# A change to a kernel

A Trainium2 kernel in raw Bass for eight cores. Each change is traced through the code before it is run; then its result is given, and at the end why.

## The inputs

From the reference program:

~~~python
D_MODEL = 2048
BATCH = 4
SEQ = 4096
DEPTH = 2
GRID_W = 64
CTX_LEN = 256
HEAD_DIM = 128
AXIS_DIM = HEAD_DIM // 2
ATT_Q_HEADS = 12
ATT_KV_HEADS = 4
ATT_GROUPS = ATT_Q_HEADS // ATT_KV_HEADS
ATT_WIDTH = ATT_Q_HEADS * HEAD_DIM
KV_WIDTH = ATT_KV_HEADS * HEAD_DIM
AUX_WIDTH = D_MODEL - ATT_WIDTH
AUX_GROUPS = 4
AUX_GROUP_DIM = AUX_WIDTH // AUX_GROUPS
CONV_WIDTH = 3
POOL_WINDOWS = (2, 4, 8, 16)
WINDOW = 128
Q_BLOCK = 128
BAND = Q_BLOCK + 2 * WINDOW
ROPE_THETA = 10000.0
FFN_HIDDEN = -(-8 * D_MODEL // (3 * 256)) * 256
N_MOD = 6
EPS = 1e-6
NEG_INF = -1e30
ATT_SCALE = HEAD_DIM ** -0.5
IN_WIDTHS_AB = (ATT_WIDTH, KV_WIDTH, KV_WIDTH, AUX_WIDTH, AUX_WIDTH, AUX_WIDTH)
IN_WIDTHS_CD = (ATT_WIDTH, KV_WIDTH, KV_WIDTH, AUX_WIDTH)
kernel_name = "hybrid_prefix_dit_block"
def setup_inputs(seed: int = 0) -> dict:
    key = jax.random.key(seed)
    keys = iter(jax.random.split(key, 64))
    f32 = jnp.float32
    def nrm(shape, scale):
        return jax.random.normal(next(keys), shape, f32) * scale
    def gain(n):
        return jnp.ones((n,), f32) + nrm((n,), 0.02)
    d_in_ab = sum(IN_WIDTHS_AB)
    d_in_cd = sum(IN_WIDTHS_CD)
    inp = {}
    inp['x'] = nrm((BATCH, SEQ, D_MODEL), 1.0)
    inp['c'] = nrm((BATCH, D_MODEL), 1.0)
    inp['ctx'] = nrm((BATCH, CTX_LEN, D_MODEL), 1.0)
    inp['c_ctx'] = nrm((D_MODEL,), 1.0)
    inp['l0_norm1_g'] = gain(D_MODEL)
    inp['l0_w_mod'] = nrm((D_MODEL, N_MOD * D_MODEL), 0.5 * D_MODEL ** -0.5)
    inp['l0_b_mod'] = nrm((N_MOD * D_MODEL,), 0.02)
    inp['l0_w_in'] = nrm((D_MODEL, d_in_ab), D_MODEL ** -0.5)
    inp['l0_q_norm_g'] = gain(HEAD_DIM)
    inp['l0_k_norm_g'] = gain(HEAD_DIM)
    inp['l0_conv_w'] = nrm((CONV_WIDTH, AUX_WIDTH), CONV_WIDTH ** -0.5)
    inp['l0_w_out'] = nrm((D_MODEL, D_MODEL), D_MODEL ** -0.5)
    inp['l0_norm2_g'] = gain(D_MODEL)
    inp['l0_w_gate'] = nrm((D_MODEL, FFN_HIDDEN), D_MODEL ** -0.5)
    inp['l0_w_up'] = nrm((D_MODEL, FFN_HIDDEN), D_MODEL ** -0.5)
    inp['l0_w_down'] = nrm((FFN_HIDDEN, D_MODEL), FFN_HIDDEN ** -0.5)
    inp['l1_norm1_g'] = gain(D_MODEL)
    inp['l1_w_mod'] = nrm((D_MODEL, N_MOD * D_MODEL), 0.5 * D_MODEL ** -0.5)
    inp['l1_b_mod'] = nrm((N_MOD * D_MODEL,), 0.02)
    inp['l1_w_in'] = nrm((D_MODEL, d_in_cd), D_MODEL ** -0.5)
    inp['l1_q_norm_g'] = gain(HEAD_DIM)
    inp['l1_k_norm_g'] = gain(HEAD_DIM)
    inp['l1_sink'] = nrm((ATT_Q_HEADS,), 0.5)
    inp['l1_pool_w'] = nrm((AUX_GROUPS, AUX_GROUP_DIM, AUX_GROUP_DIM), AUX_GROUP_DIM ** -0.5)
    inp['l1_pool_scale'] = gain(AUX_WIDTH)
    inp['l1_w_out'] = nrm((D_MODEL, D_MODEL), D_MODEL ** -0.5)
    inp['l1_norm2_g'] = gain(D_MODEL)
    inp['l1_w_gate'] = nrm((D_MODEL, FFN_HIDDEN), D_MODEL ** -0.5)
    inp['l1_w_up'] = nrm((D_MODEL, FFN_HIDDEN), D_MODEL ** -0.5)
    inp['l1_w_down'] = nrm((FFN_HIDDEN, D_MODEL), FFN_HIDDEN ** -0.5)
    inp['final_norm_g'] = gain(D_MODEL)
    return inp
~~~

## The kernel

This version passes the check below. Parts that the changes do not touch are left out, as marked.

~~~python
# ... lines 1 to 3 stand in the diff
import concourse.mybir as mybir
from concourse.bass_utils import run_bass_kernel_spmd
F32 = mybir.dt.float32
BF16 = mybir.dt.bfloat16
AF = mybir.ActivationFunctionType
ALU = mybir.AluOpType
D = 2048
KD = 16
S = 4096
LC = 256
HD = 128
NQH = 12
NKV = 4
FF = 5632
EPS = 1e-6
ATT_SCALE = HD ** -0.5
NOWN = 2176
NT = NOWN + LC
NALL = S + LC
NKT = NALL // 128
XBLK = [(0, 512), (512, 512), (1024, 512), (1536, 512), (2048, 384),
        (2432, 512), (2944, 512), (3456, 512), (3968, 384)]
XPAD = [512, 512, 512, 512, 388, 512, 512, 512, 384]
QBLK = XBLK[:5]
# ... lines 28 to 37 left out
V_CONV = _o + 16
# ... lines 39 to 41 left out
V_SEL = _o + 76
# ... lines 43 to 49 left out
class Slot:
    __slots__ = ("name", "w", "rs", "const", "lo", "hi", "over", "wt", "ws")
    def __init__(self, name):
# ... lines 53 to 56 left out
        self.lo = self.hi = None
        self.over = []
        self.wt = -1
        self.ws = None
class Sched:
    def __init__(self, nc):
        self.nc = nc
        self.q = {e: [] for e in ("pe", "act", "dve", "pool", "sp")}
# ... lines 65 to 72 left out
    def _wait(self, eng, tok):
# ... lines 74 to 79 left out
        if self.waited[eng].get(k, 0) >= val:
# ... lines 81 to 83 left out
    def _deps(self, eng, reads, writes):
        for s in reads:
            for o in s.over:
                assert o.wt <= s.wt, ("stale read", s.name, o.name)
            self._wait(eng, s.w)
            if s.ws:
                for tok in s.ws.values():
                    self._wait(eng, tok)
        for s in writes:
            if s.ws is not None:
# ... lines 94 to 98 left out
    def _mark(self, tok, reads, writes):
# ... lines 100 to 104 left out
        for s in writes:
            if s.ws is not None:
                s.ws[id(sem)] = tok
# ... lines 108 to 111 left out
    def late(self, q, out, in_, key, reads, writes, n=24):
        if not self.plan:
            self.held.append((self.nop + n, (q, out, in_, key, reads, writes)))
# ... lines 115 to 131 left out
    def op(self, eng, fn, reads=(), writes=()):
        if self.plan:
            return
        self.nop += 1
        self._flush(reads, writes)
        self._deps(eng, reads, writes)
        self.ecnt[eng] += 1
        tok = (self.esem[eng], self.ecnt[eng])
        self.q[eng].append(("op", fn, self.esem[eng]))
        self._mark(tok, reads, writes)
    def dma(self, q, out, in_, key, reads=(), writes=()):
# ... lines 143 to 146 left out
    def _dma(self, q, out, in_, key, reads=(), writes=()):
        if key not in self.dsem:
            self.dsem[key] = [self.nc.alloc_semaphore("ds_" + key), 0]
# ... lines 150 to 156 left out
    def finish(self):
        while self.held:
            self._dma(*self.held.popleft()[1])
        for o in self.esem:
            if self.ecnt[o] > 0:
                self._wait("sp", (self.esem[o], self.ecnt[o]))
        for ent in self.dsem.values():
            if ent[1]:
                self._wait("sp", (ent[0], ent[1]))
# ... lines 166 to 192 left out
class Side:
# ... lines 194 to 196 left out
    def add(self, gen):
        self.q.append(gen)
# ... lines 199 to 206 left out
    def drain(self):
        while self.step():
            pass
    def weave(self, main, rate, start=0.0):
        self.credit = -start
        for w in main:
            self.credit += rate * (1.0 if w is None else w)
# ... lines 214 to 219 left out
def build_program():
    nc = bass.Bass("TRN2", target_bir_lowering=False)
    sc = Sched(nc)
# ... lines 223 to 237 left out
    waux = din("w_aux", [4, 6, 128, 1024])
# ... lines 239 to 244 left out
    aux_d = dscr("aux", [4, 128, NT], BF16)
    u_d = dscr("ud", [128, 17, 512], BF16)
    hT_d = dscr("hT", [KD, 128, NT], F32)
    hn_d = dscr("hn", [KD, 128, NT], BF16)
    xn_d = dscr("xn1", [KD, 128, NT], BF16)
# ... lines 250 to 253 left out
    class Region:
        def __init__(self, at):
            self.at = at
        def take(self, name, words, parts=1):
            at = self.at
            self.at += words * parts
            assert self.at <= ARENA, (name, self.at)
            ss = []
            for i in range(parts):
                s = Slot(f"{name}{i}")
                s.lo, s.hi = at + i * words, at + (i + 1) * words
                for o in slots:
                    if o.lo < s.hi and s.lo < o.hi:
                        s.over.append(o)
                        o.over.append(s)
                ss.append(s)
            slots.extend(ss)
            return arena[:, at:at + words * parts], ss
    def bf(ap):
        return ap.bitcast(BF16)
    def v3(ap, a):
        return ap.rearrange("p (a b) -> p a b", a=a)
    R = Region(0)
    cb, (s_cb,) = R.take("cb", NCB // 2)
    cb = bf(cb)
    vecs, (s_vecs,) = R.take("vecs", NV)
    dvc, (s_dvc,) = R.take("dvc", 36)
    dvm, s_dvm = R.take("dvm", 32, 12)
    scvp, (s_scvp,) = R.take("scvp", 256)
    scvp = v3(bf(scvp), 16)
    mst, (s_mst,) = R.take("mst", 512)
    one32, (s_one32,) = R.take("one32", 128)
    NRING = 3
    ringa, s_ring = R.take("ring", 4096, NRING)
    ring = [bf(ringa[:, 4096 * i:4096 * (i + 1)]) for i in range(NRING)]
    s_quad = [[[[Slot(f"quad{i}{w}{a}{b}") for b in range(2)] for a in range(2)] for w in range(2)]
              for i in range(NRING)]
    BASE = R.at
    R = Region(BASE)
    xnA, s_xnA = [], []
    for b in range(5):
        a, (s_,) = R.take(f"xnA{b}", 16 * XPAD[b] // 2)
        xnA.append(v3(bf(a), 16))
        s_xnA.append(s_)
    p1 = R.at
    XG, s_XG = R.take("XG", 1024, 9)
    XG = [XG[:, 1024 * i:1024 * (i + 1)] for i in range(9)]
    p2 = R.at
    R2 = Region(p1)
    csA, s_csA = R2.take("csA", NT, 2)
    p3 = R2.at
    zb, (s_zall,) = R2.take("zb", 2440)
    gcS, s_gcS = R2.take("gcS", 512, 2)
# ... lines 307 to 312 stand in the diff
            a, s = R.take(pre + nm, w, k)
            o[nm] = [a[:, w * i:w * (i + 1)] for i in range(k)]
            if h:
                o[nm] = [bf(x) for x in o[nm]]
            o["s_" + nm] = s
        return o
    RA = Region(p2)
    TA = tset(RA, (("ko", 2, 256, 1), ("vb", 2, 256, 1), ("rs", 1, 512, 0), ("ta", 2, 512, 0), ("sqn", 5, 256, 1),
                   ("cs1", 4, 512, 0), ("tr", 1, 512, 0), ("tk", 2, 512, 0), ("t5", 1, 512, 0), ("sqh", 2, 256, 1),
                   ("kn", 2, 256, 1)))
    TX = tset(Region(p2 + 1024), (("tr", 1, 512, 0), ("tk", 1, 512, 0), ("ko", 2, 256, 1), ("kn", 1, 256, 1)), "x")
    TQ = {k: TA[k] + TX.get(k, []) for k in TA}
    TK = dict(TA, tk=TA["tk"] + [mst], s_tk=TA["s_tk"] + [s_mst])
    SQ = [list(TA["sqn"]), list(TA["s_sqn"])]
    at_ta = p2 + 256 * 4 + 512
    for i in range(4):
        a, s = Region(at_ta + 256 * i).take(f"sqx{i}", 256)
        SQ[0].append(bf(a))
        SQ[1] += s
    assert s[0].hi == at_ta + 1024 and TA["s_ta"][0].lo == at_ta and TA["s_ta"][1].hi == at_ta + 1024
    def place(off, name, words, parts=1, half=False):
        a, s = Region(BASE + off).take(name, words, parts)
        o = [a[:, words * i:words * (i + 1)] for i in range(parts)]
        return ([bf(x) for x in o] if half else o), s
    assert p1 - BASE == 19488 and p3 - BASE == 24352 and p2 - BASE == 28704
# ... lines 338 to 341 left out
    for i, off in ((0, 29216), (1, 4352)):
        a, s_qa[i] = Region(BASE + off).take(f"qa{i}_", 256, 16)
        qa[i] = v3(bf(a), 16)
    hnst, s_hnst = place(8448, "hnst", 1024, 2, True)
    hnst = [v3(x, 4) for x in hnst]
    a, s_Xb = Region(BASE + 10496).take("Xb", 512, 16)
    Xb = v3(a, 16)
    TBs = tset(Region(BASE + 24352), (("tA", 2, 512, 0), ("rs", 1, 512, 0), ("ta", 2, 512, 0), ("sq", 2, 512, 0),
# ... lines 350 to 355 left out
    a, s_Pw = Region(BASE + 33312).take("Pw", 256, 10)
    Pw = [bf(a[:, 1280 * i:1280 * (i + 1)]) for i in range(2)]
# ... lines 358 to 371 left out
    class FSet:
        def __init__(self, pre, T, hn, X, aT, S, tmp, hb, sqf):
            self.T, H = T, T // 2
            self.H = H
            def many(nm, w, offs, half=False):
                o, ss = [], []
                for i, off in enumerate(offs):
                    (x,), (y,) = place(off, f"{pre}{nm}{i}_", w, 1, half)
# ... lines 380 to 444 left out
    banks = [pairs[i // 2][:, (i % 2) * 512:(i % 2 + 1) * 512] for i in range(8)]
    s_bank = [Slot(f"bank{i}") for i in range(8)]
    s_dram = {}
    def sd(name):
        if name not in s_dram:
            s_dram[name] = Slot("d_" + name)
            s_dram[name].ws = {}
        return s_dram[name]
    class WStream:
# ... lines 454 to 473 left out
        def take(self, src, reads=()):
            if sc.plan:
                self.items.append((src, reads))
                return 0
            u = self.used
            self.used += 1
            self.pump()
            assert u < self.loaded, "ring too short for what is held"
            return self.slot.pop(u)
        def release(self, i):
            if sc.plan:
                return
            self.free.append(i)
            self.pump()
    ws = WStream()
    def w16(u, n=512):
        return ring[u][:, 0:16 * n].rearrange("p (k n) -> p k n", k=16)
    ones = cb[:, C_ONES:C_ONES + 128]
    rotm = cb[:, C_ROT:C_ROT + 128]
    def vcol(c, n=1):
        return vecs[:, c:c + n]
# ... lines 495 to 502 left out
    def mm(e, out, lhsT, rhs, start, stop):
        return e.matmul(out, lhsT=lhsT, rhs=rhs, start=start, stop=stop)
    def mod_gen(l, p, bk=7):
        for t in range(4):
            u = ws.take(W[l]["mod"][4 * p + t])
            wt = w16(u)
            wb = banks[bk]
            def f1(e, wt=wt, wb=wb):
                for kk in range(4):
                    for g in range(4):
                        k = 4 * kk + g
                        ins = mm(e, wb[32 * g:32 * g + 32, :], scvp[:, k, :], wt[:, k, :], kk == 0, kk == 3)
# ... lines 515 to 520 left out
            def f2(e, wb=wb):
                for cc in range(4):
                    ins = mm(e, wb[:, 2 * cc:2 * cc + 2], mst[:, 128 * cc:128 * cc + 128], vcol(V_SEL, 2), True, True)
# ... lines 524 to 569 left out
        for (lo, hi, j) in segs:
# ... lines 571 to 573 left out
    def apply2(l, pb_, c, segs, ta, s_ta, dst, s_dst, eng="act"):
        for (lo, hi, j) in segs:
# ... lines 576 to 619 left out
    def head_item(u, cc, T, src, s_src, c0, n, gcol, cs, s_cs, store, first=False, last=False, wsrc=None, post=None):
# ... lines 621 to 627 left out
        ko, s_ko = ix(T, "ko", h)
        t5, s_t5 = ix(T, "t5", h)
        def proj():
            pbk.append(next_bank())
            pb = pbk[0]
            if first:
                u[0] = ws.take(wsrc)
            wt = w16(u[0])
            def f(e):
                for k in range(KD):
                    ins = mm(e, banks[pb][:, 0:n], wt[:, k, cc * 128:cc * 128 + 128], src[:, k, c0:c0 + n],
                             k == 0, k == KD - 1)
                return ins
# ... lines 641 to 643 left out
        def s1():
            pb = pbk[0]
# ... lines 646 to 656 left out
        def s2b():
            pb = pbk[0]
# ... lines 659 to 679 left out
    def tok_item(u, T, src, s_src, c0, store, first=False, last=False, wsrc=None, post=None):
        v = vcount[0]
        vcount[0] += 1
        bk = []
        vb, s_vb = ix(T, "vb", v)
        def proj():
# ... lines 686 to 688 left out
            wt = w16(u[0])
            def f(e):
                for k in range(KD):
                    ins = mm(e, banks[bk[0]][:, :], src[:, k, c0:c0 + 128], wt[:, k, :], k == 0, k == KD - 1)
                return ins
# ... lines 694 to 721 left out
    def norm0_gen(i):
# ... lines 723 to 733 left out
        if i == 0:
            for c in range(KD):
                src, ss = xc(c)
                apply1(0, 1, c, segs0(b), src, ss, TA["rs"][0], TA["s_rs"][0], src, ss)
            for t in range(4):
                yield
                for c in range(4 * t, 4 * t + 4):
                    apply2(0, 0, c, segs0(b), *xc(c), xnA[tgt][:, c, :], s_xnA[tgt])
# ... lines 742 to 745 left out
        for c in range(KD + 1):
            if c < KD:
                src, ss = xc(c)
                apply1(0, 1, c, segs0(b), src, ss, TA["rs"][0], TA["s_rs"][0], *ix(TA, "ta", c))
            if c > 0:
                apply2(0, 0, c - 1, segs0(b), *ix(TA, "ta", c - 1), xnA[tgt][:, c - 1, :], s_xnA[tgt])
# ... lines 752 to 756 left out
    def load_csA():
        for t in range(2):
            sc.dma("sp", csA[:, NT * t:NT * (t + 1)], rope[t, :, 0:NT], key=f"csA{t}", writes=[s_csA[t]])
    def stage_a0(side):
# ... lines 761 to 776 left out
        for i, b in enumerate(order0):
            a, n = XBLK[b]
            tgt = i if b > 4 else b
            def pre(i=i):
                side.drain()
# ... lines 782 to 788 left out
            for h in range(NKV):
                it = head_item(uk, h, TK, xnA[tgt], [s_xnA[tgt]], 0, n, DC_QG + 1,
                               (cs[0][:, 0:n], cs[1][:, 0:n]), s_cs,
                               (kT_d[0][h, :, a:a + n], sd(f"kT0_{h}_{b}")),
# ... lines 793 to 798 left out
            for t in range(nt):
                vi.append(tok_item(uv, TA, xnA[tgt], [s_xnA[tgt]], t * 128, vstore(0, a // 128 + t),
# ... lines 801 to 803 left out
        side.drain()
        items = []
        for t in range(3):
            u = [0]
            for hh in range(4):
                for b in range(5):
                    a, n = QBLK[b]
                    h = 4 * t + hh
                    items.append(head_item(u, hh, TQ, xnA[b], [s_xnA[b]], 0, n, DC_QG,
                                           (csA[:, a:a + n], csA[:, NT + a:NT + a + n]), s_csA,
                                           (q_d[0][h, :, a:a + n], sd(f"q0_{b}")),
                                           first=(hh == 0 and b == 0), last=(hh == 3 and b == 4),
                                           wsrc=W[0]["win"][t]))
        nq = len(items)
        conv_items(items)
        for t in range(4):
            def keep(t=t):
                u = ws.take(W[1]["wout"][t])
                sc.dma("sp", wo_d[t], ring[u], key="wo1", reads=[s_ring[u]], writes=[sd(f"wo{t}")])
                ws.release(u)
            items[(12, 32, 52, nq + 7)[t]]["pre"] = keep
        items[nq + 6]["pre"] = lambda: stage_b0(side, 0)
# ... lines 826 to 838 stand in the diff
                    u[0] = ws.take(waux[c])
                    if c == 0:
                        sc.op("dve", lambda e: e.memset(zb[:, :], 0.0), writes=[s_zall])
                wt = w16(u[0], 384)
                o = (1, 2, 0)[which - 1] * 128 if which else 0
                def g(e):
                    for k in range(KD):
                        ins = mm(e, banks[bk[0]][:, 0:n], wt[:, k, o:o + 128], xnA[b][:, k, 0:n], k == 0, k == KD - 1)
                    return ins
                sc.op("pe", g, reads=[s_ring[u[0]], s_xnA[b]], writes=[s_bank[bk[0]]])
                if last:
# ... lines 850 to 856 stand in the diff
                gi = b % 2
                def A1():
                    sc.op("act", lambda e: e.activation(out=gcS[gi][:, 0:n], in_=banks[bk[0]][:, 0:n], func=AF.Copy),
                          reads=[s_bank[bk[0]]], writes=[s_gcS[gi]])
                items.append(dict(proj=f, s1=A1))
                f2, bk2, n2 = aproj(c, 2, b, False, False)
                def A2():
                    for (lo, hi, zc) in zcols(b):
                        sc.op("dve", lambda e, lo=lo, hi=hi, zc=zc: e.tensor_tensor(
                            out=zb[:, zc:zc + hi - lo], in0=banks[bk2[0]][:, lo:hi], in1=gcS[gi][:, lo:hi], op=ALU.mult),
# ... lines 867 to 899 stand in the diff
        i = 0
        while i < len(flat):
            g = [flat[i]]
            if gs == 2 and i + 1 < len(flat) and units[flat[i + 1][0]]["N"] == units[flat[i][0]]["N"]:
                g.append(flat[i + 1])
            groups.append(g)
            i += len(g)
        NG = len(groups)
        LA = len(S) // gs - 1
        LP = 1 if gs == 2 else 2
        first_g, last_g = {}, {}
        for gi, g in enumerate(groups):
            for ui, ti in g:
                first_g.setdefault(ui, gi)
                last_g[ui] = gi
# ... lines 915 to 922 left out
        cnt = [0, 0, 0]
        def nxt(k, bufs, sl):
            b = cnt[k] % len(bufs)
            cnt[k] += 1
# ... lines 927 to 968 left out
        def qk(gi):
            for k, (ui, ti) in enumerate(groups[gi]):
                un = units[ui]
                n = un["N"]
                out = banks[sb(gi, k)][:, 0:n]
                if un.get("a"):
                    out = out.rearrange("p (a b) -> p a b", a=un["a"])
                sc.op("pe", lambda e, un=un, ti=ti, out=out: mm(e, out, un["tiles"][ti][0], un["q"], True, True),
                      reads=un["kvs"] + un["qs"], writes=[s_bank[sb(gi, k)]])
# ... lines 978 to 994 left out
        def pv(gi):
            for k, (ui, ti) in enumerate(groups[gi]):
                un = units[ui]
                n = un["N"]
                ob = O[ui % 2]
                sc.op("pe", lambda e, un=un, ti=ti, k=k, n=n, ob=ob: mm(
                    e, banks[ob][:, 0:n], un["tiles"][ti][1], P(gi, k, n), ti == 0, ti == len(un["tiles"]) - 1),
                    reads=un["kvs"] + [s_P[gi % 4]], writes=[s_bank[ob]])
# ... lines 1003 to 1011 left out
        def fin(ui):
            un = units[ui]
# ... lines 1014 to 1037 left out
        for ui, un in enumerate(units):
# ... lines 1039 to 1064 left out
    def band_gen(units, S, O, DB):
        NU, LA = len(units), len(S) - 1
        def qk(si):
            un = units[si // 5]
            bk = S[si % len(S)]
            def f(e):
                for (k, lo, hi) in un["qk"][si % 5]:
                    ins = mm(e, banks[bk][:, lo:hi], k, un["q"][:, lo:hi], True, True)
                return ins
# ... lines 1074 to 1102 left out
        def pv(h, j):
            un = units[h]
# ... lines 1105 to 1107 left out
            def f(e):
                for (v, lo, hi) in un["pv"][k]:
                    ins = e.matmul(banks[ob][:, lo:hi], lhsT=v, rhs=p[:, lo:hi], start=j == 0, stop=j == 4,
                                   skip_group_check=True)
                return ins
# ... lines 1113 to 1121 left out
        def out(h):
            un = units[h]
# ... lines 1124 to 1128 left out
        for h, un in enumerate(units):
# ... lines 1130 to 1158 left out
    def load_qa(l, p, part=None):
        b = ORD[l][p]
        a, n = QBLK[b]
        i = (p + l) % 2
        qrd = [sd(f"q0_{b}")] if l == 0 else [sd(f"q1x_{t}_{si}") for t in range(2) for si, (x, y) in enumerate(SPL0[t])
                                              if a < TB[t][0] + y and TB[t][0] + x < a + n]
        for t in range(3 if part != 1 else 0):
            sc.dma("sp", qa[i][:, 4 * t:4 * t + 4, 0:n], q_d[l][4 * t:4 * t + 4, :, a:a + n].rearrange("h p n -> p h n"),
                   key=f"qa{i}{t}", reads=qrd, writes=s_qa[i][4 * t:4 * t + 4])
        if l == 0 and part != 0:
            sc.dma("sp", qa[i][:, 12:16, 0:n], aux_d[:, :, a:a + n].rearrange("h p n -> p h n"),
                   key=f"qa{i}3", reads=[sd(f"aux_{b}")], writes=s_qa[i][12:16])
# ... lines 1171 to 1173 left out
    def load_Xb(l, p, only=None):
        b = ORD[l][p]
        a, n = QBLK[b]
        for g in range(4) if only is None else (only,):
            if l == 0:
                src = xB[b][g].rearrange("p (c n) -> p c n", c=4)[:, :, 0:n]
                rd = []
            else:
                src = hT_d[4 * g:4 * g + 4, :, a:a + n].rearrange("c p n -> p c n")
                rd = hslots(a, n, "L0")
            sc.dma("sp", Xb[:, 4 * g:4 * g + 4, 0:n], src, key=f"Xb{g}", reads=rd, writes=s_Xb[4 * g:4 * g + 4])
# ... lines 1185 to 1191 left out
    def norm2_gen(l, p, nblk, cost=0.7, eng="act"):
        b = ORD[l][p]
        for c in range(KD + 1):
            if c < KD:
                apply1(l, 4, c, oseg(b), Xb[:, c, :], s_Xb[c], TBs["rs"][0], TBs["s_rs"][0], *ix(TBs, "ta", c))
            if c > 0:
                d = c - 1
                h = (d // 4) % 2
                apply2(l, 3, d, oseg(b), *ix(TBs, "ta", d), hnst[h][:, d % 4, :], s_hnst[h], eng)
                if d % 4 == 3:
                    hn_store(l, b, d)
            if p + 1 < nblk and c > 0 and c % 4 == 0:
                load_Xb(l, p + 1, c // 4 - 1)
            yield cost
    def wout_gen(l, p, nblk, F, prev, ahead=0, last=False, mid=None):
        b = ORD[l][p]
        a, n = QBLK[b]
# ... lines 1209 to 1214 left out
        def square(d):
# ... lines 1216 to 1219 left out
            else:
                sc.op("dve", lambda e: e.tensor_tensor(out=sq[:, 0:n], in0=Xb[:, d, 0:n], in1=Xb[:, d, 0:n],
                                                       op=ALU.mult), reads=[s_Xb[d]], writes=[s_sq])
        def add(d):
            if d > 0:
                sq, s_sq = ix(TBs, "sq", d)
                sc.op("dve", lambda e: e.tensor_tensor(out=acc[:, 0:n], in0=acc[:, 0:n], in1=sq[:, 0:n], op=ALU.add),
                      reads=[s_acc, s_sq], writes=[s_acc])
        for t in range(4):
            u = ws.take(W[0]["wout"][t]) if l == 0 else ws.take(wo_d[t], [sd(f"wo{t}")])
            wt = w16(u)
            for c in range(4):
                dch = 4 * t + c
                bk = F[dch % len(F)]
                if last and t == 0 and c == 0:
                    for c_ in range(4):
                        def f0(e, wt=wt, c=c_, bk=F[c_]):
                            for k in list(range(8)) + list(range(12, 16)):
                                ins = mm(e, banks[bk][:, 0:n], wt[:, k, c * 128:c * 128 + 128], qa[i][:, k, 0:n],
                                         k == 0, False)
                            return ins
                        sc.op("pe", f0, reads=[s_ring[u]] + s_qa[i][0:8] + s_qa[i][12:16], writes=[s_bank[F[c_]]])
# ... lines 1242 to 1245 left out
                for kq in range(4) if not (last and t == 0) else ():
                    def f(e, wt=wt, c=c, kq=kq, bk=bk):
                        for k in range(4 * kq, 4 * kq + 4):
                            ins = mm(e, banks[bk][:, 0:n], wt[:, k, c * 128:c * 128 + 128], qa[i][:, k, 0:n],
                                     k == 0, k == KD - 1)
                        return ins
                    sc.op("pe", f, reads=[s_ring[u]] + s_qa[i][4 * kq:4 * kq + 4], writes=[s_bank[bk]])
                    if kq == 0:
# ... lines 1254 to 1256 left out
                    if kq == 3 and dch > 0:
                        square(dch - 1)
                    if kq == 2 and dch > 1:
                        add(dch - 2)
                    if kq < 3:
                        yield 1.0
                if last and t == 0:
                    def f1(e, wt=wt, c=c, bk=bk):
                        for k in range(8, 12):
                            ins = mm(e, banks[bk][:, 0:n], wt[:, k, c * 128:c * 128 + 128], qa[i][:, k, 0:n],
                                     False, k == 11)
                        return ins
                    sc.op("pe", f1, reads=[s_ring[u]] + s_qa[i][8:12], writes=[s_bank[bk]])
# ... lines 1270 to 1273 left out
                if c == 3:
                    ws.release(u)
                for (lo, hi, j) in oseg(b):
                    sc.op("dve", lambda e, dch=dch, lo=lo, hi=hi, j=j, bk=bk: e.scalar_tensor_tensor(
                        out=Xb[:, dch, lo:hi], in0=banks[bk][:, lo:hi], scalar=mcol(l, j, 2, dch),
                        in1=Xb[:, dch, lo:hi], op0=ALU.mult, op1=ALU.add),
                        reads=[s_bank[bk], s_mod(l, 2), s_Xb[dch]], writes=[s_Xb[dch]])
                if c == 3:
                    sc.late("sp", hT_d[4 * t:4 * t + 4, :, a:a + n].rearrange("c p n -> p c n"),
                            Xb[:, 4 * t:4 * t + 4, 0:n], f"hs{t}", s_Xb[4 * t:4 * t + 4], [sd(f"hm{l}_{b}")], 60)
                yield 1.0 if len(F) > 1 else 1.3
        if p + 2 < nblk:
            load_qa(l, p + 2)
        square(KD - 1)
        yield 1.0 if l == 0 else 3.0
        add(KD - 2)
        add(KD - 1)
        yield 1.0 if l == 0 else 3.0
        bk = F[0]
        sc.op("pe", lambda e: mm(e, banks[bk][:, 0:n], one32[:, :], acc[:, 0:n], True, True),
              reads=[s_acc, s_one32], writes=[s_bank[bk]])
        rstd(n, bk, TBs["rs"][0][:, 0:n], TBs["s_rs"][0])
        yield 1.5
    def wout_last(side, l, p, nblk, prev):
# ... lines 1298 to 1304 stand in the diff
        side.add(norm2_gen(l, p, nblk, 2.0))
    def stage_b0(side, step=1):
        kvl = [(p, g) for p in range(5) for g in range(NKV)]
        def kv_load(k):
            if k >= len(kvl):
                return
            b, g = kvl[k]
            i = k % 2
            sc.dma("sp", kvb[i][:, 0:NALL], kT_d[0][g], key=f"kv{i}k",
                   reads=[sd(f"kT0_{g}_{x}") for x in range(9)], writes=[s_kvb[i]])
            sc.dma("sp", kvb[i][:, NALL:2 * NALL], v_d[0][g].rearrange("p t d -> p (t d)"), key=f"kv{i}v",
                   reads=[sd(f"v0_{t}") for t in range(NKT)] + [s_kvb[i]], writes=[s_kvb[i]])
        if step == 0:
            kv_load(0)
# ... lines 1319 to 1326 stand in the diff
            q, s_q = qa[p % 2], s_qa[p % 2]
            new = []
            for g in range(NKV):
                k = NKV * p + g
                kv = kvb[k % 2]
# ... lines 1332 to 1341 stand in the diff
                                        out=q[:, h, 0:n], outs=[s_q[h]], hook=hook if h == 3 * g else None))
                else:
                    sl = s_q[3 * g:3 * g + 3]
                    new.append(dict(q=q[:, 3 * g:3 * g + 3, 0:128], qs=sl, N=384, a=3, tiles=tiles, kvs=kvs,
                                    out=q[:, 3 * g:3 * g + 3, 0:128], outs=sl, hook=hook))
                    for h in range(3 * g, 3 * g + 3):
# ... lines 1348 to 1366 stand in the diff
                sc.dma("sp", dst[:, :, 0:256], kT_d[1][:, :, NOWN:NT].rearrange("g p n -> p g n"), key="kc1",
                       reads=[sd("kT1_1")], writes=[s_])
            else:
                sc.dma("sp", dst[:, :, :].rearrange("p g (t d) -> p g t d", t=2),
                       v_d[1][:, :, 17:19, :].rearrange("g p t d -> p g t d"), key="vc1",
                       reads=[sd("v1_17"), sd("v1_18")], writes=[s_])
        load_ub(0)
        kw_load(0)
        load_qa(1, 0)
    def win(b):
        j0 = 4 * b
        return j0, max(j0 - 1, 0), min(j0 + 4, 16)
    def load_ub(b):
        if b < 4:
            j0, lo, hi = win(b)
            sc.dma("sp", ub[:, 0:hi - lo + 1, :], u_d[:, lo:hi + 1, :], key="ub",
                   reads=[sd(f"u_{t}") for t in range(lo, hi + 1)], writes=[s_ub])
    def kw_load(b):
        if b < 4:
# ... lines 1386 to 1388 left out
            sc.dma("sp", kw[i][:, :, 0:128 * nb], kT_d[1][:, :, 128 * lo:128 * (hi + 1)].rearrange("g p n -> p g n"),
                   key=f"kw{i}", reads=[sd("kT1_0")] + ([sd("kT1_1")] if b > 1 else []), writes=[s_kw[i]])
            sc.dma("sp", vw[i][:, :, 0:128 * nb].rearrange("p g (t d) -> p g t d", d=128),
                   v_d[1][:, :, lo:hi + 1, :].rearrange("g p t d -> p g t d"), key=f"vw{i}",
                   reads=[sd(f"v1_{t}") for t in range(lo, hi + 1)], writes=[s_vw[i]])
    def stage_b1(side):
        def pool_gen(b, F=(6, 7)):
            j0, lo, hi = win(b)
            i = (b + 1) % 2
            for g in range(4):
                b0, b1 = F[g % 2], F[(g + 1) % 2]
                def f(e, g=g, b0=b0):
                    for qt in range(4):
                        jt = j0 + qt
                        rels = [r for r in (-1, 0, 1) if lo <= jt + r <= hi]
                        for ii, r in enumerate(rels):
                            wh = 3 if (jt == 0 and r == 0) else (r + 1)
                            bm = cb[:, C_BM + (g * 4 + wh) * 128:C_BM + (g * 4 + wh + 1) * 128]
                            ins = mm(e, banks[b0][:, qt * 128:(qt + 1) * 128],
                                     ub[:, jt + r - lo, g * 128:(g + 1) * 128], bm, ii == 0, ii == len(rels) - 1)
                    return ins
                sc.op("pe", f, reads=[s_ub, s_cb], writes=[s_bank[b0]])
                pi = g % 2
                sc.op("act", lambda e, pi=pi, b0=b0: e.activation(out=pls[pi][:, :], in_=banks[b0][:, :], func=AF.Copy),
                      reads=[s_bank[b0]], writes=[s_pls[pi]])
                yield
                sc.op("pe", lambda e, g=g, pi=pi, b1=b1: mm(e, banks[b1][:, :], cb[:, C_PW + g * 128:C_PW + (g + 1) * 128],
                                                     pls[pi][:, :], True, True),
                      reads=[s_pls[pi], s_cb], writes=[s_bank[b1]])
                sc.op("dve", lambda e, g=g, b1=b1: e.tensor_scalar(out=qa[i][:, 12 + g, :], in0=banks[b1][:, :],
                                                            scalar1=vcol(V_PSC + g), scalar2=None, op0=ALU.mult),
                      reads=[s_bank[b1], s_vecs], writes=[s_qa[i][12 + g]])
                yield 1.5
            load_ub(b + 1)
        load_Xb(1, 0)
        load_qa(1, 1)
        steps = [iter(())]
# ... lines 1426 to 1432 left out
        for b in range(4):
# ... lines 1434 to 1436 left out
            for h in range(NQH):
# ... lines 1438 to 1449 left out
                def begin(b=b):
                    side.drain()
                    if b > 1:
                        steps[0] = norm2_gen(1, b - 2, 4)
                    side.add(beside(pool_gen(b), steps[0], 7))
                def start(b=b):
                    kw_load(b + 1)
                    if b > 0:
                        side.add(wout_gen(1, b - 1, 4, (6, 7), steps[0]))
                units.append(dict(q=q[:, h, :], s_q=s_qa[1 - i][h], lo=0 if j0 else 128, qk=parts(kt, kc1),
                                  pv=parts(vt, vc1), kvs=[s_kc1, s_vc1, s_kw[i], s_vw[i]], sink=dcol(DC_SINKE + h),
                                  rate=(0.2, 1.4, 1.55, 1.55)[b], hooks=[(-3, begin), (6, start)] if h == 0 else []))
        side.weave(band_gen(units, (0, 1, 2), (3, 4), 5), 1.0)
        side.drain()
        wout_last(side, 1, 3, 4, norm2_gen(1, 2, 4))
# ... lines 1465 to 1496 left out
    def ffn_gen(l, tb, loads, after=None):
# ... lines 1498 to 1500 left out
        H, N = fs.H, fs.N
# ... lines 1502 to 1535 left out
        def unit(u, wh, ui, f0, sums):
# ... lines 1537 to 1556 left out
            pb = [banks[i][:, 0:N] for i in (a, b, c)]
# ... lines 1558 to 1560 left out
            def prod(A, sA, B, sB, out, s_out, start):
                def f(e):
                    for k in range(8):
                        ins = e.matmul(out, lhsT=A[:, k, :], rhs=B[k], start=start and k == 0, stop=k == 7,
                                       skip_group_check=True)
                    return ins
                sc.op("pe", f, reads=[sA] + sB, writes=[s_out])
# ... lines 1568 to 1623 left out
                        def f():
                            if len(us_) < jj + 2:
                                us_.append(ws.take(W[l]["wgu"][half * 11 + jj + 1]))
                            ssum(us_[jj + 1], 0, m)
# ... lines 1628 to 1658 left out
        for half in range(2):
# ... lines 1660 to 1671 left out
            def add():
                if pend:
                    o, so, a, b = pend.pop(0)
                    sc.op("dve", lambda e: e.tensor_tensor(out=accf[:, a:b], in0=accf[:, a:b], in1=o, op=ALU.add),
                          reads=[s_accf, so], writes=[s_accf])
            for t in range(8):
                u = ws.take(W[l]["wd"][half * 8 + t])
                wt = ring[u][:, 0:5632].rearrange("p (f n) -> p f n", f=22)
                for c2 in range(2):
# ... lines 1681 to 1683 left out
                    for si, (a, b) in enumerate(spl):
                        bk = q[0] % 4
                        q[0] += 1
                        def f(e, a=a, b=b, bk=bk, c2=c2, wt=wt):
                            for f_ in range(22):
                                ins = mm(e, banks[bk][:, 0:b - a], wt[:, f_, c2 * 128:c2 * 128 + 128], aT[f_][:, a:b],
                                         f_ == 0, f_ == 21)
                            return ins
# ... lines 1692 to 1739 left out
        for si, (a, b) in enumerate(spl):
# ... lines 1741 to 1747 left out
            for t in range(8):
                u = ws.take(W[l]["wd"][8 + t])
                wt = ring[u][:, 0:5632].rearrange("p (f n) -> p f n", f=22)
                for c2 in range(2):
# ... lines 1752 to 1756 left out
                    def f(e, a=a, b=b, bk=bk, c2=c2, wt=wt):
                        for f_ in range(22):
                            ins = mm(e, banks[bk][:, 0:b - a], wt[:, f_, c2 * 128:c2 * 128 + 128], aT[f_][:, a:b],
                                     f_ == 0, f_ == 21)
                        return ins
# ... lines 1762 to 1797 left out
    def norm1_gen(tb):
# ... lines 1799 to 1802 left out
        for g in range(KD // w):
            for si, (a, b) in enumerate(SPL0[tb]):
                n = b - a
                segs = [(0, n, 0)]
                if tb == 1 and b > NOWN - c0:
                    m = max(NOWN - c0 - a, 0)
                    segs = ([(0, m, 0)] if m else []) + [(m, n, 1)]
# ... lines 1810 to 1812 left out
        cnt = [0]
        def compute(p, X, s_X):
            g, a, b, segs = p[3:]
# ... lines 1816 to 1849 left out
    def load_xn1(g):
        T = TB[0][1]
        sc.dma("sp", xn1[0][g], xn_d[2 * g:2 * g + 2, :, 0:T].rearrange("c p n -> p c n"),
               key=f"xn1{g}", reads=[sd(f"xn1_{g}")], writes=[s_xn1[0][g]])
    def a1_items(side, tb):
# ... lines 1855 to 1876 left out
        for which in range(2):
# ... lines 1878 to 1897 left out
        items[0]["pre"] = pre if tb == 0 else (lambda: (side.drain(), pre()))
# ... lines 1899 to 1901 left out
    def body():
        hcount[0] = vcount[0] = bcount[0] = 0
        side = Side()
# ... lines 1905 to 1910 left out
        side.drain()
# ... lines 1912 to 1915 left out
        side.drain()
# ... lines 1917 to 1920 left out
        side.drain()
        side.add(paced(final_gen(), 6.0))
        side.weave(ffn_gen(1, 1, {}), 1.0)
        side.drain()
    sc.plan = True
    body()
    sc.plan = False
# ... lines 1928 to 1998 left out
def _tiles(w, kp, n):
    w = np.asarray(w, np.float32)
    K, N = w.shape
# ... lines 2002 to 2021 left out
def kernel(**inp):
# ... lines 2023 to 2032 left out
    for core in range(8):
# ... lines 2034 to 2061 left out
        cw = np.asarray(inp["l0_conv_w"], f32)
        if mirror:
            cw = cw[::-1]
# ... lines 2065 to 2069 left out
        cv = np.zeros((128, 16, 2), f32)
# ... lines 2071 to 2092 left out
~~~

## The check

Each version is built for the chip and then run in the instruction-level simulator with its race detector on. The run must end, and the outputs must be finite and agree with the reference within bounds. A version can fail by a data race, a semaphore race, a deadlock, NaN or inf, wrong values, a read of memory that it has not written, or a refusal by the build. The simulator fills memory that was never written with NaN and refuses most reads of bytes that still belong to an earlier tile. The race detector takes semaphore waits and drains, with what follows from them, as order. Queue order serves between TensorE's matmuls and transposes, except in the row-tile case below; on another engine it does not order a compute instruction's write after an earlier compute instruction's read, whatever the distance. It also counts as data races, when nothing orders them, two engines on one PSUM bank and 32-partition quadrant, reads included; two matmuls from different row tiles of one tiling mode into one bank and quadrant; and two Pool instructions in which different Q7 cores both read or both write the same 16 partitions, the cores being counted from each operand's start partition. A wait on an engine's compute instruction covers its earlier compute instructions. Most reads of SBUF or PSUM bytes last written under another tensor's name are refused, padding included.

## Change 1, to the kernel above

~~~diff
--- before.py
+++ after.py
@@ -1,3 +1,4 @@
+import itertools
 import numpy as np
 from collections import deque
 import concourse.bass as bass
@@ -307,6 +308,12 @@
     gcS = [gcS[:, 512 * i:512 * i + 512] for i in range(2)]
     cvt, (s_cvt,) = R2.take("cvt", 512)
     assert R2.at <= p2
+    sv, (s_sv,) = Region(BASE + 28336).take("sv", 12)
+    (zb2, (s_zb2,)), (cvt2, (s_cvt2,)) = (Region(BASE + o).take(nm, w) for o, nm, w in
+                                          ((25376, "zb2", 1420), (27820, "cvt2", 512)))
+    gcB, s_gcB = Region(BASE + 26796).take("gcB", 512, 2)
+    koB, s_koB = Region(BASE + 28448).take("koB", 256, 2)
+    koB = [bf(koB[:, 256 * i:256 * (i + 1)]) for i in range(2)]
     def tset(R, spec, pre=""):
         o = {}
         for nm, k, w, h in spec:
@@ -826,13 +833,12 @@
         for _ in pipe(items):
             pass
     def conv_items(items):
-        zseg = {4: [(0, 128, 2049), (128, 384, 2179), (384, 385, 2177)]}
         cnt = [0, 0]
         u = [0]
         def aproj(c, which, b, first, last):
             bk = []
             cnt[0] += 1
-            n = QBLK[b][1] + (1 if b == 4 and which else 0)
+            n = 512
             def f():
                 bk.append(next_bank())
                 if first:
@@ -850,7 +856,7 @@
                     ws.release(u[0])
             return f, bk, n
         def zcols(b):
-            return zseg.get(b, [(0, 512, 1 + 512 * b)])
+            return [(0, 512, 1 + 512 * b)]
         for c in range(4):
             def gcu(b, c=c):
                 f, bk, n = aproj(c, 1, b, b == 0, False)
@@ -867,33 +873,95 @@
                             reads=[s_bank[bk2[0]], s_gcS[gi]], writes=[s_zall])
                 items.append(dict(proj=f2, s1=A2))
             def gb(b, c=c):
-                f, bk, n = aproj(c, 0, b, False, b == 4)
+                f, bk, n = aproj(c, 0, b, False, b == 1)
                 p = cnt[1]
                 cnt[1] += 1
                 a = QBLK[b][0]
                 def A():
-                    cw = V_CONV + 3 * c
-                    for (lo, hi, zc) in zcols(b)[:2]:
-                        m = hi - lo
-                        o = cvt[:, lo:hi]
-                        sc.op("dve", lambda e, o=o, zc=zc, m=m: e.tensor_scalar(
-                            out=o, in0=zb[:, zc:zc + m], scalar1=vcol(cw + 1), scalar2=None, op0=ALU.mult),
-                            reads=[s_zall, s_vecs], writes=[s_cvt])
-                        for d, w in ((-1, 0), (1, 2)):
-                            sc.op("dve", lambda e, o=o, zc=zc, m=m, d=d, w=w: e.scalar_tensor_tensor(
-                                out=o, in0=zb[:, zc + d:zc + d + m], scalar=vcol(cw + w), in1=o,
-                                op0=ALU.mult, op1=ALU.add), reads=[s_zall, s_vecs, s_cvt], writes=[s_cvt])
+                    m = 512 - b
+                    taps(zb, s_zall, 1 + 512 * b, m, c, cvt, s_cvt)
                     ko, sko = ix(TA, "ko", p)
-                    sc.op("dve", lambda e: e.tensor_tensor(out=ko[:, 0:n], in0=banks[bk[0]][:, 0:n], in1=cvt[:, 0:n],
+                    sc.op("dve", lambda e: e.tensor_tensor(out=ko[:, 0:m], in0=banks[bk[0]][:, 0:m], in1=cvt[:, 0:m],
                                                            op=ALU.mult),
                           reads=[s_bank[bk[0]], s_cvt], writes=[sko])
-                    sc.late("sp", aux_d[c, :, a:a + n], ko[:, 0:n], f"{sko.name}", [sko], [sd(f"aux_{b}")])
+                    if b == 1:
+                        sc.op("act", lambda e: e.activation(out=sv[:, 3 * c:3 * c + 1], in_=banks[bk[0]][:, 511:512],
+                                                            func=AF.Copy), reads=[s_bank[bk[0]]], writes=[s_sv])
+                        sc.op("act", lambda e: e.activation(out=sv[:, 3 * c + 1:3 * c + 3], in_=zb[:, 1023:1025],
+                                                            func=AF.Copy), reads=[s_zall], writes=[s_sv])
+                    sc.late("sp", aux_d[c, :, a:a + m], ko[:, 0:m], f"{sko.name}", [sko], [sd(f"aux_{b}")])
                 items.append(dict(proj=f, s1=A))
             gcu(0)
-            for b in range(1, 5):
-                gcu(b)
-                gb(b - 1)
-            gb(4)
+            gcu(1)
+            gb(0)
+            gb(1)
+    def taps(z, s_z, zc, m, c, cv, s_cv, lo=0):
+        cw = V_CONV + 3 * c
+        o = cv[:, lo:lo + m]
+        sc.op("dve", lambda e: e.tensor_scalar(out=o, in0=z[:, zc:zc + m], scalar1=vcol(cw + 1), scalar2=None,
+                                               op0=ALU.mult), reads=[s_z, s_vecs], writes=[s_cv])
+        for d, w in ((-1, 0), (1, 2)):
+            sc.op("dve", lambda e, d=d, w=w: e.scalar_tensor_tensor(
+                out=o, in0=z[:, zc + d:zc + d + m], scalar=vcol(cw + w), in1=o, op0=ALU.mult, op1=ALU.add),
+                reads=[s_z, s_vecs, s_cv], writes=[s_cv])
+    def conv_gen(bk):
+        segs = {2: [(0, 512, 2)], 3: [(0, 512, 514)], 4: [(0, 128, 1026), (128, 384, 1156), (384, 385, 1154)]}
+        cnt = [0]
+        sc.op("dve", lambda e: e.memset(zb2[:, :], 0.0), writes=[s_zb2])
+        pb = banks[bk]
+        for c in range(4):
+            u = ws.take(waux[c])
+            wt = w16(u, 384)
+            def prod(which, b, n):
+                for kq in range(4):
+                    def f(e, kq=kq):
+                        for k in range(4 * kq, 4 * kq + 4):
+                            ins = mm(e, pb[:, 0:n], wt[:, k, 128 * which:128 * which + 128], xnA[b][:, k, 0:n],
+                                     k == 0, k == KD - 1)
+                        return ins
+                    sc.op("pe", f, reads=[s_ring[u], s_xnA[b]], writes=[s_bank[bk]])
+                    if kq < 3:
+                        yield 1.0
+            def conv(b):
+                n, a = QBLK[b][1], QBLK[b][0]
+                for lo, hi, zc in segs[b][:2]:
+                    taps(zb2, s_zb2, zc, hi - lo, c, cvt2, s_cvt2, lo)
+                ko, sko = koB[cnt[0] % 2], s_koB[cnt[0] % 2]
+                cnt[0] += 1
+                sc.op("dve", lambda e: e.tensor_tensor(out=ko[:, 0:n], in0=pb[:, 0:n], in1=cvt2[:, 0:n], op=ALU.mult),
+                      reads=[s_bank[bk], s_cvt2], writes=[sko])
+                sc.late("sp", aux_d[c, :, a:a + n], ko[:, 0:n], f"{sko.name}", [sko], [sd(f"aux_{b}")])
+            sc.op("act", lambda e, c=c: e.activation(out=zb2[:, 0:2], in_=sv[:, 3 * c + 1:3 * c + 3], func=AF.Copy),
+                  reads=[s_sv], writes=[s_zb2])
+            for b in (2, 3, 4):
+                n = QBLK[b][1] + (b == 4)
+                yield from prod(1, b, n)
+                g, s_g = gcB[:, 512 * (b % 2):512 * (b % 2) + n], s_gcB[b % 2]
+                sc.op("act", lambda e, g=g, n=n: e.activation(out=g, in_=pb[:, 0:n], func=AF.Copy),
+                      reads=[s_bank[bk]], writes=[s_g])
+                yield 1.3
+                yield from prod(2, b, n)
+                for lo, hi, zc in segs[b]:
+                    sc.op("dve", lambda e, lo=lo, hi=hi, zc=zc, g=g: e.tensor_tensor(
+                        out=zb2[:, zc:zc + hi - lo], in0=pb[:, lo:hi], in1=g[:, lo:hi], op=ALU.mult),
+                        reads=[s_bank[bk], s_g], writes=[s_zb2])
+                yield 1.3
+                if b == 2:
+                    taps(zb2, s_zb2, 1, 1, c, cvt2, s_cvt2)
+                    ko, sko = koB[cnt[0] % 2], s_koB[cnt[0] % 2]
+                    cnt[0] += 1
+                    sc.op("dve", lambda e, ko=ko, c=c: e.tensor_tensor(
+                        out=ko[:, 0:1], in0=sv[:, 3 * c:3 * c + 1], in1=cvt2[:, 0:1], op=ALU.mult),
+                        reads=[s_sv, s_cvt2], writes=[sko])
+                    sc.late("sp", aux_d[c, :, 1023:1024], ko[:, 0:1], f"{sko.name}", [sko], [sd("aux_1")])
+                else:
+                    yield from prod(0, b - 1, 512)
+                    conv(b - 1)
+                    yield 1.3
+            yield from prod(0, 4, 384)
+            ws.release(u)
+            conv(4)
+            yield 1.3
     def attn_gen(units, gs, S, O, DB):
         flat = [(ui, ti) for ui, un in enumerate(units) for ti in range(len(un["tiles"]))]
         groups = []
@@ -1298,7 +1366,7 @@
         xs = xsum_gen(l, 0)
         for k, _ in enumerate(wout_gen(l, p, nblk, (0, 1, 2, 3), prev, 0, True,
                                        lambda: load_hn(l, 0, (0, 4, 1, 5, 2, 6, 3, 7)))):
-            if k >= 28:
+            if k >= 24:
                 next(xs, None)
         for _ in xs:
             pass
@@ -1319,8 +1387,8 @@
             load_qa(0, 0, 0)
             return
         load_qa(0, 0, 1)
-        load_qa(0, 1)
-        steps = [iter(())]
+        load_qa(0, 1, 0)
+        steps, tail = [iter(())], [None]
         units = []
         for p, b in enumerate(ORD[0]):
             n = QBLK[b][1]
@@ -1332,10 +1400,7 @@
                 tiles = [(kv[:, 128 * t:128 * t + 128], kv[:, NALL + 128 * t:NALL + 128 * t + 128], None)
                          for t in range(NKT)]
                 kvs = [s_kvb[k % 2]]
-                def hook(k=k):
-                    kv_load(k + 1)
-                    if k == 1:
-                        load_Xb(0, 0)
+                hook = lambda k=k: kv_load(k + 1)
                 if b < 4:
                     for h in range(3 * g, 3 * g + 3):
                         new.append(dict(q=q[:, h, 0:n], qs=[s_q[h]], N=n, tiles=tiles, kvs=kvs,
@@ -1348,19 +1413,23 @@
                         new.append(dict(q=q[:, h, 128:384], qs=[s_q[h]], N=256, tiles=tiles[17:19],
                                         kvs=kvs, out=q[:, h, 128:384], outs=[s_q[h]]))
             for un in new:
-                un["rate"] = (0.105, 0.345, 0.4, 0.97, 0.4)[p]
+                un["rate"] = (0.78, 0.345, 0.4, 0.97, 0.4)[p]
             def start(p=p):
                 steps[0] = norm2_gen(0, p - 2, 5, 0.7, "dve") if p > 1 else iter(())
                 side.add(wout_gen(0, p - 1, 5, (7,), steps[0], 5))
+                if p == 4:
+                    tail[0] = norm2_gen(0, 3, 5, 0.7, "dve")
+                    side.add(itertools.islice(tail[0], 9))
             if p > 0:
-                new[0]["before"] = side.drain
+                new[0]["before"] = side.drain if p > 1 else lambda: (side.drain(), load_Xb(0, 0), load_qa(0, 1, 1))
                 new[0]["start"] = start
             units += new
+        side.add(conv_gen(7))
         for p in (2, 3, 4):
             side.add(mod_gen(0, p))
         side.weave(attn_gen(units, 2, (0, 1, 2, 3), (4, 5), 6), 1.0, 1.0)
         side.drain()
-        wout_last(side, 0, 4, 5, norm2_gen(0, 3, 5))
+        wout_last(side, 0, 4, 5, tail[0])
     def b1_loads():
         for t, (dst, s_) in enumerate(((kc1, s_kc1), (vc1, s_vc1))):
             if t == 0:
~~~

### Trace

1. Hunks in order.
 - `import itertools` is added.
 - New arena slots at BASE+: `sv` 28336..28348, `zb2` 25376..26796, `cvt2` 27820..28332, `gcB` 26796..27820, `koB` 28448..28960.
 - `conv_items` shrinks to blocks 0 and 1. It stores `sv` per channel group, and its aux store for b=1 has 511 columns.
 - `taps` and `conv_gen(bk)` are new. `conv_gen` handles blocks 2 to 4 on one PSUM bank (7) with ring slots from `ws.take(waux[c])`.
 - `wout_last` starts xsum at k>=24.
 - `stage_b0`: `load_qa(0, 1, 0)` comes early. Part 1 and `load_Xb(0, 0)` move to the `before` of p=1. The rate is 0.78, the tail norm2 is split by `islice(..., 9)`, and `side.add(conv_gen(7))` goes in front of the mod generators.

2. Space of the new slots. `zb` is 24352..26792, `gcS` ends at 27816, `cvt` ends at 28328, and p2 is at 28704. `sv` at 28336 lies above `cvt`, so the conv items do not overwrite it. `zb2`+1420 = 26796 meets `gcB`, which ends at 27820 where `cvt2` begins; `cvt2` ends at 28332, below `sv`. `koB1` is 28704..28960, on top of TA `ko0`; `take` records it in `over`. `TBs` has `tA` at 24352..25376, then rs at 25376. So `tA`, if attention uses it, stays clear of `zb2`. The TBs names in the cut lines cannot be placed.

3. Is xnA[2..4] still intact while `conv_gen` runs beside p=0? xnA2 is 8192..12288, xnA3 ends at 16384 and xnA4 at 19488. qa[1] slots 0..11 cover 4352..7424, inside xnA1 only. Slot 15 is 8192..8448, which would hit xnA2, but `load_qa(0, 1, 1)` now follows `side.drain()`. Xb at 10496..18688 hits xnA2 to xnA4, and its load follows the same drain. The kvb placement is in cut lines. On the printed places nothing overwrites these inputs.

4. Convolution indices. In the first part `zb` index = position+1: b=0 fills 1..512 and b=1 fills 513..1024. The taps of b=1 with m=511 read up to index 1024. `sv` keeps gate column 511 and z at 1022 and 1023. In the second part `zb2[0:2]` holds those two and b=2 begins at 2. The single tap at centre 1 reads 0, 1, 2 and goes to aux column 1023. Block 3 is 514..1025; block 4 is 1026..1153, halo 1154, zero 1155, then 1156..1411, with 1412 zero from the memset. The old spacing 2049/2177/2179 is the same. The arithmetic is right, and each conv(b-1) follows the production of z for b.

5. Item count. There are now six conv items per c, 24 in all, and `items[nq + 7]` and `items[nq + 6]` exist. The `release` falls at index nq+5 for c=0 and the next take at nq+6, so at most two slots are held at nq+7. That fits NRING = 3.

6. When do the instruction functions run? `Sched.op` only does `self.q[eng].append(("op", fn, self.esem[eng]))`; the function takes an engine `e` and is called later, after `body()` has queued everything. The emitting lines are cut, but the code relies on this: `f1(e, wt=wt, wb=wb)`, `f0(e, wt=wt, c=c_, bk=F[c_])` and `def f(e, a=a, b=b, bk=bk, c2=c2, wt=wt)` all freeze loop variables. So each new closure has to be checked for names that are rebound.

7. `taps`: o, z, zc, m and cw are locals of one call, and d and w are bound by default. Fine. In `conv`, ko, n and sko are local to the call; `aux_d[c, ...]` is evaluated at once. In the main loop `g=g, n=n, c=c, ko=ko` are bound.

8. `prod` has `def f(e, kq=kq)`. Inside it are `pb`, `which`, `b`, `n` and `wt`. The middle three are arguments of the `prod` call and are safe; `pb` never changes. `wt` is assigned in `conv_gen` by `wt = w16(u, 384)` inside `for c in range(4)`. It belongs to the frame of `conv_gen`, so all `prod` functions, although redefined per c, share one cell. Does anything freeze it? Neither `prod` nor `f` takes `wt` as an argument. When f finally runs, `wt` is the value from c=3.

9. Consequence by slots. With no ring slot held and three slots, waux[0], waux[1], waux[2] sit in different slots X, Y, Z. No other ring user runs beside p=0 before the mod generators.
 - c=0: `u`=X. After the last product `ws.release(u)` appends X to the free list and `pump` loads the fourth item, waux[3], into X.
 - c=3: `u`=X, so the final `wt` views ring[X].
 - c=0 functions therefore read X and happen to be right.
 - c=1: the dependency is `reads=[s_ring[u], s_xnA[b]]` with u=Y, so the wait is for Y's load, but the matmul takes its stationary operand from ring[X].
 - c=2: the same, with the wait on Z and the read from X.

10. Is the c=1 read of X ordered against the DMA that fills X with waux[3]? The DMA waits for the PE instructions marked as readers of `s_ring[X]`, which end with c=0's `prod(0, 4, 384)`. It does not wait for c=1's, since those are marked as readers of Y. PE waits for that load only at c=3's first product, as the first that names `s_ring[X]`. Between them all 36 function calls of c=1 (nine products of four) read X with no semaphore edge either way. The Trainium skill's DMA page, "Two DMAs through the same engine are not ordered", leaves only the completion semaphore as order for DMA data, and PE has not waited on it. So this is an SBUF read/write pair that nothing orders.

11. Would it otherwise show as values? c=1 and c=2 would use weights of group 0 or 3 in place of their own, which gives finite wrong aux outputs. That is real as well, but the detector meets the unordered pair during the run, before any output is compared. The pump policy is partly cut; a late refill of X would leave mainly wrong values.

12. Remaining places. `tail[0]` is made at p=4, is advanced nine steps after `wout_gen(0, 3, ...)` and is passed on to `wout_last` as `prev`, so its state continues. Its `load_Xb(0, 4, 0)` at c=4 follows the reads of chunks 0..3. For k>=24 the xsum generator is only advanced four steps sooner; its slots are in cut lines.

13. Weighing. The unbound `wt` is certain in the printed text. It makes TensorE read a ring slot other than the one waited for, while the ring refill writes that slot. The forecast is a data race on the ring in SBUF, with wrong values as the second choice, should the refill prove ordered by cut lines.

Verdict before the run: it fails with a data race (chance of passing: 4 in 100).

### Result

The version was refused by the build.

~~~text
ValueError: Your last dimension for aux ap.ap=[[2432, 128]] isn't contiguous! This results in O(n) DMAs for 1 element each. Fix or silence with `dma_start(..., allow_slow_non_contiguous=True)` or `with nc.allow_non_contiguous_dma(reason=...)`, which add [1, 1] padding
  line 2019, in build_program: sc.emit()
  line 191, in emit: @block.sync
  line 193, in _: run(qs["sp"], e)
  line 177, in run: e.dma_start(out=it[1], in_=it[2]).then_inc(it[3], 16)
~~~

## Trying a fix

The message refuses an access to `aux` with pattern [[2432, 128]]: 128 rows at pitch NT = 2176 + 256 and no unit-step dimension. `aux_d[c, :, 1023:1024]`, new in `conv_gen`, has that shape, because its one-column dimension drops out. A repair needs a store with a contiguous run, so columns 1022 and 1023 move together: block 1 stores 510 columns, and `sv` keeps two gate columns and z at 1021 to 1023. Every `zb2` index shifts by one. Two hidden slips are mended too. Step 8's shared `wt` is frozen in `prod`'s `f`. At b == 1 ACT copies column 511 out of the bank while DVE reads the same bank, both listed only as readers, so those copies go to DVE.

~~~diff
--- before.py
+++ after.py
@@ -309,5 +309,5 @@
     cvt, (s_cvt,) = R2.take("cvt", 512)
     assert R2.at <= p2
-    sv, (s_sv,) = Region(BASE + 28336).take("sv", 12)
+    sv, (s_sv,) = Region(BASE + 28336).take("sv", 20)
     (zb2, (s_zb2,)), (cvt2, (s_cvt2,)) = (Region(BASE + o).take(nm, w) for o, nm, w in
                                           ((25376, "zb2", 1420), (27820, "cvt2", 512)))
@@ -879,5 +879,5 @@
                 a = QBLK[b][0]
                 def A():
-                    m = 512 - b
+                    m = 512 - 2 * b
                     taps(zb, s_zall, 1 + 512 * b, m, c, cvt, s_cvt)
                     ko, sko = ix(TA, "ko", p)
@@ -886,8 +886,8 @@
                           reads=[s_bank[bk[0]], s_cvt], writes=[sko])
                     if b == 1:
-                        sc.op("act", lambda e: e.activation(out=sv[:, 3 * c:3 * c + 1], in_=banks[bk[0]][:, 511:512],
-                                                            func=AF.Copy), reads=[s_bank[bk[0]]], writes=[s_sv])
-                        sc.op("act", lambda e: e.activation(out=sv[:, 3 * c + 1:3 * c + 3], in_=zb[:, 1023:1025],
-                                                            func=AF.Copy), reads=[s_zall], writes=[s_sv])
+                        sc.op("dve", lambda e: e.tensor_copy(sv[:, 5 * c:5 * c + 2], banks[bk[0]][:, 510:512]),
+                              reads=[s_bank[bk[0]]], writes=[s_sv])
+                        sc.op("dve", lambda e: e.tensor_copy(sv[:, 5 * c + 2:5 * c + 5], zb[:, 1022:1025]),
+                              reads=[s_zall], writes=[s_sv])
                     sc.late("sp", aux_d[c, :, a:a + m], ko[:, 0:m], f"{sko.name}", [sko], [sd(f"aux_{b}")])
                 items.append(dict(proj=f, s1=A))
@@ -906,5 +906,5 @@
                 reads=[s_z, s_vecs, s_cv], writes=[s_cv])
     def conv_gen(bk):
-        segs = {2: [(0, 512, 2)], 3: [(0, 512, 514)], 4: [(0, 128, 1026), (128, 384, 1156), (384, 385, 1154)]}
+        segs = {2: [(0, 512, 3)], 3: [(0, 512, 515)], 4: [(0, 128, 1027), (128, 384, 1157), (384, 385, 1155)]}
         cnt = [0]
         sc.op("dve", lambda e: e.memset(zb2[:, :], 0.0), writes=[s_zb2])
@@ -915,5 +915,5 @@
             def prod(which, b, n):
                 for kq in range(4):
-                    def f(e, kq=kq):
+                    def f(e, kq=kq, wt=wt):
                         for k in range(4 * kq, 4 * kq + 4):
                             ins = mm(e, pb[:, 0:n], wt[:, k, 128 * which:128 * which + 128], xnA[b][:, k, 0:n],
@@ -932,5 +932,5 @@
                       reads=[s_bank[bk], s_cvt2], writes=[sko])
                 sc.late("sp", aux_d[c, :, a:a + n], ko[:, 0:n], f"{sko.name}", [sko], [sd(f"aux_{b}")])
-            sc.op("act", lambda e, c=c: e.activation(out=zb2[:, 0:2], in_=sv[:, 3 * c + 1:3 * c + 3], func=AF.Copy),
+            sc.op("act", lambda e, c=c: e.activation(out=zb2[:, 0:3], in_=sv[:, 5 * c + 2:5 * c + 5], func=AF.Copy),
                   reads=[s_sv], writes=[s_zb2])
             for b in (2, 3, 4):
@@ -948,11 +948,11 @@
                 yield 1.3
                 if b == 2:
-                    taps(zb2, s_zb2, 1, 1, c, cvt2, s_cvt2)
+                    taps(zb2, s_zb2, 1, 2, c, cvt2, s_cvt2)
                     ko, sko = koB[cnt[0] % 2], s_koB[cnt[0] % 2]
                     cnt[0] += 1
                     sc.op("dve", lambda e, ko=ko, c=c: e.tensor_tensor(
-                        out=ko[:, 0:1], in0=sv[:, 3 * c:3 * c + 1], in1=cvt2[:, 0:1], op=ALU.mult),
+                        out=ko[:, 0:2], in0=sv[:, 5 * c:5 * c + 2], in1=cvt2[:, 0:2], op=ALU.mult),
                         reads=[s_sv, s_cvt2], writes=[sko])
-                    sc.late("sp", aux_d[c, :, 1023:1024], ko[:, 0:1], f"{sko.name}", [sko], [sd("aux_1")])
+                    sc.late("sp", aux_d[c, :, 1022:1024], ko[:, 0:2], f"{sko.name}", [sko], [sd("aux_1")])
                 else:
                     yield from prod(0, b - 1, 512)
~~~

Two adjacent bf16 columns give each row a unit-step run, which should pass the build. `sv` ends at 28356, below `koB` at 28448, and the last zero of `zb2` is index 1413 of 1420. Taps at centres 1 and 2 read indices 0 to 3, positions 1021 to 1024. The bound `wt` and the DVE copies close both hidden slips. What stays open is the placement of slots in left-out lines and the call form of `tensor_copy`; passing is likelier than not. Chance of passing: 77 in 100.

The patched version passed the check.

The run confirms that the two-column store builds and that the whole passes the simulator's check; it was not run on a chip. The patch cures the refused pattern. A contiguous run was not the only repair, as the text before the patch has it: the message also offers `allow_slow_non_contiguous=True`, which would keep the one-column store with its one-element transfers. The bound `wt` and the DVE copies were not tested alone, so neither is proven. All eight `sv` copies leave ACT, though only the four that read the bank had a conflict with DVE; the four from `zb` could have stayed.

## Why change 1 failed

The deciding rule comes from the message: in a raw Bass kernel like this one the builder refuses a DMA whose last dimension is not contiguous, unless the code allows it by one of the two means that the message names. The Trainium skill's DMA page gives its reason: such a dimension lowers to one descriptor per element. Before the change every convolution store to `aux_d` covered a whole block of 512 or 384 columns, so its last dimension was a contiguous run. The refusal comes in `emit`, when the queued `e.dma_start` for `sp` is built, before any instruction is simulated.

On a chip. The build refuses this version, so no program exists and nothing reaches a chip.

The trace in hindsight. Step 4 stopped short, though its indices hold. It followed the store to "aux column 1023", found the arithmetic right and closed. It assumed that any slice can be a DMA operand. Step 7 looked at the `aux_d` store in `conv` and at the bound names of the main loop, and at when they are evaluated; it did not look at the shape of the one-column store.

The `wt` capture of steps 8 to 10 is in the printed text, but no run reached it: the refusal came first, and the patched version binds `wt`. Step 13 ranked it first without asking what the builder rejects, so its forecast of a data race was wrong, and so was step 11 where it has the detector meet the pair during the run: nothing was run.

No step visited the new ACT read of the bank beside the DVE read. The printed part of `_deps` makes a read wait on writers alone, so a PSUM bank conflict was likely (not run). The patched version puts both reads on DVE.

To carry over. When a change splits a store at a block edge, write out the DRAM access pattern of the leftover piece: one column of a row-major tensor leaves only the row stride, which in a raw Bass kernel this builder refuses unless the code explicitly allows it. Do this before tracing races, since the refusal comes first.
